# A change to a kernel

A Trainium2 kernel in raw Bass. Each change is traced through the code before it is run; then its result is given, and at the end why.

## The inputs

From the reference program:

~~~python
D_MODEL = 1024
BATCH = 1
SEQ = 256
DEPTH = 1
D_MIX = D_MODEL
ATTN_HEAD_DIM = 64
ATTN_HEADS = (D_MIX // 2) // ATTN_HEAD_DIM
ATTN_KV_HEADS = 2
ATTN_WIDTH = ATTN_HEADS * ATTN_HEAD_DIM
ATTN_KV_WIDTH = ATTN_KV_HEADS * ATTN_HEAD_DIM
WINDOW = 128
BLOCK = 128
ROPE_THETA = 10000.0
GLA_HEADS = 4
GLA_WIDTH = D_MIX - ATTN_WIDTH
GLA_DV = GLA_WIDTH // GLA_HEADS
GLA_DK = GLA_DV // 2
GLA_QK_WIDTH = GLA_HEADS * GLA_DK
GLA_GATE_RANK = 16
GLA_GATE_TAU = 16.0
GLA_CHUNK = 64
D_FF = 2816
PLE_DIM = 256
EPS = 1e-6
IN_SIZES = (ATTN_WIDTH, ATTN_KV_WIDTH, ATTN_KV_WIDTH,
            GLA_QK_WIDTH, GLA_QK_WIDTH, GLA_WIDTH, GLA_GATE_RANK, GLA_WIDTH)
D_IN = sum(IN_SIZES)
DEPTH_2 = 2
N_AB_LAYERS = (DEPTH_2 + 1) // 2
N_C_LAYERS = DEPTH_2 // 2
M_HEADS = 4
M_QK_DIM = 64
M_V_DIM = 128
M_CHUNK = 64
GATE_SOFTCAP = 15.0
G_HEADS = 4
G_K_DIM = 128
G_V_DIM = 128
G_CHUNK = 64
SHORT_CONV = 4
C_HEADS = 8
C_K_DIM = D_MODEL // C_HEADS
C_V_DIM = D_MODEL // C_HEADS
C_CHUNK = 32
def setup_inputs(seed=0):
    out = dict(first_inputs(seed))
    for name, value in second_inputs(seed + 1).items():
        if name != "x":
            out[name + "_2"] = value
    return out
def setup_inputs(seed=0):
    import zlib
    import numpy as np
    out = dict(_drawn_inputs(seed))
    spreads = {}
    factors = {'q_norm': 6.104,
     'k_norm': 5.215,
     'attn_sinks': 31.34,
     'ple_gate_norm': 3.801,
     'ffn_conv_b_2': 2.739}
    for name, (base, spread) in spreads.items():
        noise = np.random.default_rng([zlib.crc32(name.encode()), seed]).standard_normal(out[name].shape)
        drawn = base * np.exp(spread * noise) if base else spread * noise
        out[name] = __import__('jax').numpy.asarray(drawn.astype(out[name].dtype))
    for name, factor in factors.items():
        out[name] = (out[name] * factor).astype(out[name].dtype)
    return out
~~~

## The kernel

This version passes the check below. Parts that the changes do not touch are left out, as marked.

~~~python
from contextlib import ExitStack
import numpy as np
import concourse.bass as bass
from concourse import mybir
F32 = mybir.dt.float32
F32R = mybir.dt.float32r
U32 = mybir.dt.uint32
ALU = mybir.AluOpType
ACT = mybir.ActivationFunctionType
AX_X = mybir.AxisListType.X
P = 128
SEQ = 256
NT = SEQ // P
D = 1024
# ... lines 15 to 25 left out
PARTS = [("ffn0", 3 * GROUPS), ("mix0", 10), ("mix0o", 4), ("ffn1", 3 * GROUPS), ("emb", 1), ("ple", 4),
         ("ab", 15), ("abo", 4), ("ffn2", 3 * GROUPS), ("hg", 16), ("hgo", 4), ("ffn3", 3 * GROUPS)]
# ... lines 28 to 49 left out
class Steps:
# ... lines 51 to 57 left out
    def did(self, engine, name):
        assert name not in self.made, name
        self.count[engine] = self.count.get(engine, 0) + 1
        self.made[name] = (f"{engine}_done", self.count[engine])
        return self.sem(f"{engine}_done"), 1
    def after(self, name):
        if self.numbered is None:
            return self.sem("pe_done"), 1
        s, n = self.numbered[name]
        return self.sem(s), n
def build(nc, A, out, numbered, stop=None):
    const_at, _ = shape_constants()
    ctx = ExitStack()
    with ctx:
        steps = Steps(nc, ctx, numbered)
        after = steps.after
# ... lines 74 to 82 left out
        hidh = sb("hidh", [P, 2, 2, SEQ], F32R)
# ... lines 84 to 88 left out
        zero_r = sb("zero_r", [P, P], F32R)
        arena = sb("arena", [P, 13824])
        psum = ctx.enter_context(nc.psum_tensor("psum", [P, 8, BANK], F32))
# ... lines 92 to 100 left out
        def bank(b, a=0, n=BANK):
            return psum[:, b, a:a + n]
# ... lines 103 to 129 left out
        GAINS = [("ffn0", [A["ffn1_norm"][0]], "ffn0.n11"), ("mix0", [A["mix_norm"][0]], "mix0.n11"),
                 ("ffn1", [A["ffn2_norm"][0]], "ffn1.n11"), ("emb", [A["ple_norm"][0]], "emb.e1"),
                 ("ple", [A["ple_gate_norm"][0]], "ple.n11"),
                 ("ab", [ng[0, 0]], "ab.n11"), ("abh", [A["ab_m_norm_2"][0], A["ab_g_norm_2"][0]], "ab.last"),
                 ("abp", [ng[0, 1]], "abo.p11"),
                 ("ffn2", [ng[0, 2]], "ffn2.n11"), ("ffn2p", [ng[0, 3]], "ffn2.p11"),
                 ("hg", [ng[1, 0]], "hg.n11"), ("hgh", [A["c_norm_2"][0]], "hg.last"), ("hgp", [ng[1, 1]], "hgo.p11"),
                 ("ffn3", [ng[1, 2]], "ffn3.n11"), ("ffn3p", [ng[1, 3]], "ffn3.p11")]
# ... lines 138 to 141 left out
        def pool_gain(pool, name):
            n, _ = gain_at[name]
# ... lines 144 to 160 left out
        FFN = SWIGLU + CONVFF
# ... lines 162 to 173 left out
        def sp_gate_up(sp, s, i, n, g):
            wg, wu, _ = FFN[n]
# ... lines 176 to 204 left out
        def split_hi(act, p, shape=(4, 512), i=0):
# ... lines 206 to 209 left out
            r, hi, _ = piece_of(p, shape)
            nc.scalar.activation(hi, r, ACT.Copy).then_inc(hi_done, 1)
        def split_lo(dve, p, shape=(4, 512), i=0):
# ... lines 213 to 218 left out
        def three(pe_out, sh, sl, mh, ml, start, stop):
            nc.tensor.matmul(pe_out, sh, mh, start=start, stop=False, skip_group_check=True)
            nc.tensor.matmul(pe_out, sh, ml, start=False, stop=False, skip_group_check=True)
            return nc.tensor.matmul(pe_out, sl, mh, start=False, stop=stop, skip_group_check=True)
        def pe_turn(pe, X, t, b, to, tile, ready):
            pe.wait_ge(*after(ready))
            for c in range(4):
                last = nc.tensor.transpose(bank(to, c * P, P), tile[:, t, b * BANK + c * P:b * BANK + c * P + P], ident)
# ... lines 227 to 230 left out
        def act_turn(act, X, t, b, at):
            src, hi, _ = turned(t, b, at)
# ... lines 233 to 249 left out
        ADD = {"ffn0": 0.5, "mix0o": 1.0, "ffn1": 0.5}
        POST = {"abo": "abp", "ffn2": "ffn2p", "hgo": "hgp", "ffn3": "ffn3p"}
        TILE_FIRST = ("mix0", "ple", "ab")
# ... lines 253 to 257 left out
        def turn_bank(X, t, b):
            return (4 if X == "hg" else 0) + 2 * t + b
# ... lines 260 to 272 left out
        def act_between(act, prev, X):
# ... lines 274 to 277 left out
            def gate(t, b):
                act.wait_ge(*product_ready(prev, t, b))
                nc.scalar.activation(cut(sgm, t, b), bank(2 * t + b), ACT.Sigmoid).then_inc(*steps.did("act", f"ple.g{t}{b}"))
# ... lines 281 to 285 left out
            if prev != "ple":
# ... lines 287 to 304 left out
            elif X in TILE_FIRST:
                if prev == "ple":
# ... lines 307 to 310 left out
                if prev != "ple":
                    act_rstd(act, X, "ss", 0)
                if prev == "ple":
                    gate(1, 0)
                first_pieces(split_hi, act, X, (2,))
                if prev != "ple":
                    squares(1, 0)
                turn(0, 0)
                if prev == "ple":
                    gate(1, 1)
                if X == "ple":
                    act.wait_ge(used, 2 * first_slot["ple"])
                turn(0, 1)
                if prev == "ple":
                    squares(1, 0)
                first_pieces(split_hi, act, X, (3,))
                squares(1, 1)
                if prev != "ple":
# ... lines 329 to 362 left out
        def pool_between(pool, prev, X):
            if prev != "ple":
# ... lines 365 to 369 left out
                nc.gpsimd.tensor_scalar(m, total[:, 2 * t:2 * t + 1], EPS, None, ALU.add).then_inc(*steps.did("pool", f"{X}.ssm{t}"))
                pool.wait_ge(*after(f"{X}.ss{t}1"))
                pool.wait_ge(*after(f"{X}.ssm{t}"))
                nc.gpsimd.tensor_tensor(m, m, total[:, 2 * t + 1:2 * t + 2], ALU.add).then_inc(*steps.did("pool", f"{X}.ssn{t}"))
                pool.wait_ge(*after(f"{X}.ssn{t}"))
                nc.gpsimd.tensor_tensor(m, m, half_power[:, 0:1], ALU.pow).then_inc(*steps.did("pool", f"{X}.ssr{t}"))
        def dve_between(dve, prev, X):
            post = prev in POST
            def product_gain(t, b):
                g = gain_of(dve, POST[prev])
                dve.wait_ge(*after(f"{prev}.ps{t}{b}"))
                nc.vector.tensor_tensor(cut(nrm, t, b), bank(2 * t + b), g[:, b * BANK:b * BANK + BANK], ALU.mult)\
                    .then_inc(*steps.did("dve", f"{prev}.p{t}{b}"))
            def gated(t, b):
                dve.wait_ge(*after(f"ple.g{t}{b}"))
                nc.vector.tensor_tensor(cut(sgm, t, b), cut(sgm, t, b), cut(emb, t, b), ALU.mult).then_inc(*steps.did("dve", f"ple.m{t}{b}"))
            def add(t, b):
                hh = cut(h, t, b)
                if prev in ADD:
                    dve.wait_ge(*product_ready(prev, t, b))
                    last = nc.vector.scalar_tensor_tensor(hh, bank(2 * t + b), ADD[prev], hh, ALU.mult, ALU.add)
                elif post:
                    dve.wait_ge(*after(f"{prev}.psr{t}"))
                    dve.wait_ge(*after(f"{prev}.p{t}{b}"))
                    last = nc.vector.scalar_tensor_tensor(hh, cut(nrm, t, b), row_sums(prev)[1][:, t:t + 1], hh, ALU.mult, ALU.add)
                else:
                    gated(t, b)
                    dve.wait_ge(*after(f"ple.m{t}{b}"))
                    last = nc.vector.tensor_tensor(hh, hh, cut(sgm, t, b), ALU.add)
                last.then_inc(*steps.did("dve", f"{prev}.h{t}{b}"))
            def normed(t, b):
                g = gain_of(dve, X)
                dve.wait_ge(*after(f"{X}.ssr{t}"))
                nc.vector.scalar_tensor_tensor(cut(nrm, t, b), cut(h, t, b), row_sums(X)[1][:, t:t + 1],
                                               g[:, b * BANK:b * BANK + BANK], ALU.mult, ALU.mult)\
                    .then_inc(*steps.did("dve", f"{X}.n{t}{b}"))
            def turn(t, b):
                dve_turn(dve, X, t, b, turn_bank(X, t, b))
            if post:
                product_gain(0, 0)
                product_gain(0, 1)
                add(0, 0)
                add(0, 1)
                if X:
                    normed(0, 0)
                    normed(0, 1)
                product_gain(1, 0)
                add(1, 0)
                product_gain(1, 1)
                add(1, 1)
                if X:
                    turn(0, 0)
            elif X in TILE_FIRST:
                add(0, 0)
                add(0, 1)
                normed(0, 0)
                normed(0, 1)
                add(1, 0)
                first_pieces(split_lo, dve, X, (2,))
# ... lines 429 to 437 stand in the diff
                return
            elif prev == "x":
                normed(0, 0)
                normed(0, 1)
                normed(1, 0)
                normed(1, 1)
                for t, b in BANKS:
                    turn(t, b)
                return
            else:
                add(0, 0)
                add(0, 1)
                normed(0, 0)
                normed(0, 1)
                add(1, 0)
                add(1, 1)
                turn(0, 0)
            if X:
                normed(1, 0)
                normed(1, 1)
                turn(1, 0)
                turn(0, 1)
                turn(1, 1)
        EARLY_TURN = {"ffn0": 2, "mix0o": 2, "ffn1": 2, "ple": 3}
        def pe_turn_first(pe, X):
            for b in range(2):
                pe_turn(pe, X, 0, b, turn_bank(X, 0, b), nrm, f"{X}.n0{b}")
# ... lines 465 to 490 stand in the diff
                    if k % 2 == 0:
                        wait_turned(pe, X, k // 2)
                    piece(1, k)
        def wait_turned(pe, X, b):
            pe.wait_ge(*after(f"{X}.xl1{b}"))
        def pe_piece(pe, p, hi, lo, start, i=0, tile=None):
            pe.wait_ge(lo_done, p + 1 + 2 * RING * i)
            wh, wl = weights(p, 1, D)
            for t, b in BANKS:
                if tile in (None, t):
                    tok, col = slice(t * P, t * P + P), slice(b * BANK, b * BANK + BANK)
                    last = three(bank(2 * t + b), hi[:, tok], lo[:, tok], wh[:, 0, col], wl[:, 0, col], start=start, stop=False)
            if tile != 0:
                last.then_inc(used, 1)
        def pe_last_pieces(pe, X, p, parts, split=(), ready={}):
            following = dict(steps_of).get(X)
            early = EARLY_TURN.get(X) if following else None
            rest = [n for n in range(len(parts)) if n not in split]
            order = [(0, b, n) for b in range(2) for n in split]
            order += [(0, b, n) for b in range(2) for n in rest]
            order += [(1, b, n) for b in range(2) for n in range(len(parts))]
            waited = set()
            for t, b, n in order:
                if n not in waited:
                    waited.add(n)
                    if n in ready:
                        pe.wait_ge(*ready[n])
                    pe.wait_ge(lo_done, p + n + 1)
                if (t, b, n) == (1, 1, early):
                    pe_turn_first(pe, following)
                hi, lo = parts[n]
                tok, col = slice(t * P, t * P + P), slice(b * BANK, b * BANK + BANK)
                wh, wl = weights(p + n, 1, D)
                last = three(bank(2 * t + b), hi[:, tok], lo[:, tok], wh[:, 0, col], wl[:, 0, col],
                             start=False, stop=(n == len(parts) - 1))
                if (t, b) == (1, 1):
                    last.then_inc(used, 1)
                elif n == len(parts) - 1:
                    last.then_inc(*steps.did("pe", f"{X}.acc{t}{b}"))
        def pe_out(pe, part, k, tile=None):
            if k == 0 and tile is None:
                wait_turned(pe, part, 0)
            pe_piece(pe, 2 * first_slot[part] + k, xh[:, k, :], xl[:, k, :], k == 0, tile=tile)
        def pe_out_last(pe, part):
            wait_turned(pe, part, 1)
            first = 4
            for k in range(4, first):
                pe_out(pe, part, k)
            pe_last_pieces(pe, part, 2 * first_slot[part] + first, [(xh[:, k, :], xl[:, k, :]) for k in range(first, 8)])
        def pe_unit(pe, p, rows=(), columns=(), shape=(4, 512), which=(0, 1, 2, 3), tile=None):
            for k in which:
                pe.wait_ge(lo_done, p + k + 1)
                wh, wl = weights(p + k, shape[0] // 2, shape[1])
                for kk in range(2):
                    kc = 2 * k + kk
                    for c0, c1, outs, starts in rows:
                        for t in range(NT) if tile is None else (tile,):
                            tok = slice(t * P, t * P + P)
                            last = three(outs[t], xh[:, kc, tok], xl[:, kc, tok], wh[:, kk, c0:c1], wl[:, kk, c0:c1],
# ... lines 550 to 579 left out
        def pe_down(pe, n, g, q, p, i):
            pe.wait_ge(hid_lo, g + n * GROUPS + 1)
            for c in range(2):
                pe_piece(pe, p + c, hidh[:, q, c, :], hidl[:, q, c, :], False, i)
        def pe_ffn(pe, n):
# ... lines 585 to 588 left out
            for b in range(4):
                nc.tensor.matmul(bank(b), zero_r[:, :], xh[:, 0:2, :], start=True, stop=True, skip_group_check=True)
# ... lines 591 to 603 left out
            pe_last_pieces(pe, X, b + 10, [(hidh[:, q, c, :], hidl[:, q, c, :]) for q in (1, 0) for c in range(2)],
# ... lines 605 to 607 left out
        def act_hidden(act, n, g, q, p, i):
            G0 = n * GROUPS
            first = isinstance(g, int) and g == 0
            act.wait_ge(used, p + 2 * RING * i - (0 if first else 2))
# ... lines 612 to 645 left out
        def act_hid_hi(act, n, g, q, p, i):
# ... lines 647 to 649 left out
            nc.scalar.activation(hidh[:, q], hp[:, q], ACT.Copy).then_inc(hid_hi, 1)
        def dve_hid_lo(dve, n, g, q):
            dve.wait_ge(hid_hi, g + n * GROUPS + 1)
            nc.vector.tensor_tensor(hidl[:, q], hp[:, q], hidh[:, q].bitcast(F32), ALU.subtract).then_inc(hid_lo, 1)
        def act_ffn(act, n, following):
# ... lines 655 to 681 left out
            first_pieces(split_hi, act, following, (0, 1))
            if n == 1:
                act_turn_p(act)
        def dve_ffn(dve, n, following):
# ... lines 686 to 712 left out
            first_pieces(split_lo, dve, following, (0, 1))
# ... lines 714 to 717 left out
        def more_pieces(split, eng, st):
            if st in ("ple", "ab"):
                first_pieces(split, eng, st, (4, 5))
        def first_pieces(split, eng, st, which):
            for k in which if st in stages else ():
                if st in ("ple", "ab"):
                    first, shape = (2 * first_slot["emb"], (2, D)) if st == "ple" else (2 * first_slot["ab"], (8, 16))
                    split(eng, first + k, shape if k < 2 else (4, 512) if st == "ab" else (2, D))
                else:
                    split(eng, 2 * first_slot[st] + k)
# ... lines 728 to 742 left out
        PROJ = {
            "mix0": [unit(w_in, (AQ, AK)), unit(w_in, (AK, GK)), unit(w_in, (GK, GV), (GR, GO)),
# ... lines 745 to 747 left out
            "ple": wide(w_ple),
            "abo": wide(A["ab_w_out_2"][0]),
            "hgo": wide(A["c_w_out_2"][0]),
            "ab": [[((8, 16), [((ALL, ALL, slice(8 * m, 8 * m + 8)), ab_in.rearrange("(k p) n -> p k n", p=P)[:, :, a:a + 8])
# ... lines 752 to 754 left out
            "hg": [unit(c_in, (n, n + 512)) for n in (1024, 0, 1536, 512, 2048, 3072, 3584, 2560)],
# ... lines 756 to 775 left out
        def pe_a_proj(pe):
            X = "mix0"
# ... lines 778 to 785 left out
        def act_a_rows(act):
            act.wait_ge(used, piece_at("mix0", 2))
# ... lines 788 to 963 left out
        def act_g_q(act):
            act.wait_ge(used, piece_at("mix0", 2))
            nc.scalar.activation(gq, bank(4), ACT.Copy, scale=0.125).then_inc(*steps.did("act", "g.q"))
        def dve_g_k(dve):
            dve.wait_ge(used, piece_at("mix0", 3))
            nc.vector.tensor_copy(gk, bank(5)).then_inc(*steps.did("dve", "g.k"))
            nc.vector.tensor_copy(glrT, psum[0:16, 6, 0:256]).then_inc(*steps.did("dve", "g.rT"))
        def pe_g_v(pe, which):
            pe.wait_ge(*after("a.kn"))
            pe_unit(pe, piece_at("mix0", 3), rows=[(0, 512, [bank(3), bank(7)], (True, True))], which=which)
        def act_g_v(act):
            act.wait_ge(used, piece_at("mix0", 4))
# ... lines 976 to 978 left out
        def pe_g_gate(pe, which):
            pe.wait_ge(*after("g.v1"))
            pe_unit(pe, piece_at("mix0", 4), rows=[(0, 512, [bank(3), bank(7)], (True, True))], which=which)
        def pe_g_alpha(pe):
            pe.wait_ge(*after("g.rT"))
            for c in range(2):
                last = nc.tensor.matmul(bank(6, c * 256, 256), gate_up[:, c * P:c * P + P], glrT, start=(c == 0), stop=True,
                                        skip_group_check=True)
# ... lines 987 to 1006 left out
                part = slice(c * 256, c * 256 + 256)
                nc.vector.tensor_tensor_scan(gb[:, part], ones.broadcast_to([P, 256]), la[:, part], 0.0, ALU.mult, ALU.add)\
                    .then_inc(*steps.did("dve", f"g.cum{c}"))
            dve.wait_ge(*after("g.cum1"))
            nc.vector.tensor_scalar(gb, gb, 1.0 / 16.0, None, ALU.mult).then_inc(*steps.did("dve", "g.b"))
        def dve_level_x(dve, X, n, half, b, e, ready):
            blocks = lambda a: a.rearrange("p (m r) -> p m r", r=2 * half)
            left, right = slice(0, half), slice(half, 2 * half)
            for name in ready:
                dve.wait_ge(*after(name))
            ref = blocks(b)[:, :, half - 1:half].broadcast_to([P, b.shape[1] // (2 * half), half])
            nc.vector.tensor_tensor(blocks(e)[:, :, right], blocks(b)[:, :, right], ref, ALU.subtract)\
                .then_inc(*steps.did("dve", f"{X}.x{n}r"))
            nc.vector.tensor_tensor(blocks(e)[:, :, left], ref, blocks(b)[:, :, left], ALU.subtract)\
                .then_inc(*steps.did("dve", f"{X}.x{n}"))
        def dve_level_l(dve, X, n, half, q, k, e, l, ready=()):
            blocks = lambda a: a.rearrange("p (m r) -> p m r", r=2 * half)
            left, right = slice(0, half), slice(half, 2 * half)
            for name in ready:
                dve.wait_ge(*after(name))
            dve.wait_ge(*after(f"{X}.e{n}"))
            nc.vector.tensor_tensor(blocks(l)[:, :, right], blocks(q)[:, :, right], blocks(e)[:, :, right], ALU.mult)\
                .then_inc(*steps.did("dve", f"{X}.l{n}r"))
            nc.vector.tensor_tensor(blocks(l)[:, :, left], blocks(k)[:, :, left], blocks(e)[:, :, left], ALU.mult)\
                .then_inc(*steps.did("dve", f"{X}.l{n}"))
        def act_level(act, X, n, e):
            act.wait_ge(*after(f"{X}.x{n}"))
            nc.scalar.activation(e, e, ACT.Exp).then_inc(*steps.did("act", f"{X}.e{n}"))
        ALL_LEVELS = [P] + LEVELS
        BANKS2 = ((4, 5), (6, 7))
        G_ORDER = [8, 0, 1, 2, 3, 4, 5, 6, 7]
        def pe_g_step(pe, s):
            n = G_ORDER[s]
            for name in (("a.pT11", "a.pT20"), ("a.pT21", "g.sil1"))[s] if s < 2 else (f"g.put{G_ORDER[s - 2]}",):
                pe.wait_ge(*after(name))
            if n < len(ALL_LEVELS):
                pe.wait_ge(*after(f"g.l{n}"))
                l = r = g_l[n % 2]
            else:
                l, r = gk, gq
            for c in range(2):
                if n == 0:
                    for par in range(2):
                        part = slice(64 * par, 64 * par + 64)
                        last = nc.tensor.matmul(bank(BANKS2[s % 2][par], c * P, P), l[part, c * 256:c * 256 + P],
                                                r[part, c * 256 + P:c * 256 + 256], start=True, stop=True)
                    continue
                for t in range(NT):
                    tok = slice(c * 256 + t * P, c * 256 + t * P + P)
                    for par in range(2):
                        part = slice(64 * par, 64 * par + 64)
                        last = nc.tensor.matmul(bank(BANKS2[s % 2][par], (2 * c + t) * P, P), l[part, tok], r[part, tok],
                                                start=True, stop=True)
            last.then_inc(*steps.did("pe", f"g.P{n}"))
        def pe_g_levels(pe):
            for s in range(1, len(G_ORDER)):
                pe_g_step(pe, s)
                if s == 2:
                    for t in range(NT):
# ... lines 1066 to 1071 stand in the diff
            dve.wait_ge(*after(f"g.P{n}"))
            if n == 0:
                nc.vector.tensor_copy(g_cross, psum[:, b:b + 2, 0:256]).then_inc(*steps.did("dve", "g.put0"))
                return
            dve.wait_ge(*after({8: "g.at0", 1: "g.put8"}.get(n, f"g.put{n - 1}")))
            eight = lambda a: a.rearrange("p (k n) -> p k n", k=8)
            at, new = g_at.rearrange("p q n -> p (q n)"), psum[:, b:b + 2, :].rearrange("p q n -> p (q n)")
            if n == 8:
                mask = ident.bitcast(U32).unsqueeze(1).broadcast_to([P, 8, P])
                nc.vector.copy_predicated(eight(at), mask, eight(new)).then_inc(*steps.did("dve", "g.put8"))
                return
            half = ALL_LEVELS[n]
            right = lambda a: a.rearrange("p (k m r) -> p k m r", k=8, r=2 * half)[:, :, :, half:]
            mask = cst(f"level{half}").rearrange("p (m r) -> p m r", r=2 * half)[:, :, half:]
            mask = mask.bitcast(U32).unsqueeze(1).broadcast_to([P, 8, P // (2 * half), half])
            nc.vector.copy_predicated(right(at), mask, right(new)).then_inc(*steps.did("dve", f"g.put{n}"))
        def dve_g_exponents(dve, n):
            dve_level_x(dve, "g", n, ALL_LEVELS[n], gb, g_e[n % 2], [f"g.l{n - 2}"] if n >= 2 else ["g.b"])
        def dve_g_decayed(dve, n):
            ready = [f"g.P{n - 2}"] if n >= 2 else ["a.eT21"] if n == 1 else ["g.q"]
            dve_level_l(dve, "g", n, ALL_LEVELS[n], gq, gk, g_e[n % 2], g_l[n % 2], ready)
        def dve_g_levels(dve):
            levels = len(ALL_LEVELS)
            for n in range(2, levels):
                dve_g_put(dve, n - 1)
                dve_g_decayed(dve, n)
                if n + 2 < levels:
                    dve_g_exponents(dve, n + 2)
                if n in (3, 4):
                    dve_turn(dve, "mix0o", n - 3, 0, n - 3)
                if n in (5, 6):
                    out_splits(split_lo, dve, "mix0o", (n - 5,))
            for s in (levels - 1, levels):
                dve_g_put(dve, s)
        def act_g_levels(act):
            for n in range(2, len(ALL_LEVELS)):
                act_level(act, "g", n, g_e[n % 2])
                if n == 3:
                    for t in range(NT):
                        act_turn(act, "mix0o", t, 0, t)
                if n >= 3:
                    out_splits(split_hi, act, "mix0o", (n - 3,) if n < 7 else ())
        def act_g_gate(act):
            act.wait_ge(used, piece_at("mix0o", 0))
            act.wait_ge(*after("a.eT21"))
            for t, b in ((0, 3), (1, 7)):
                nc.scalar.activation(sil[:, t, :], bank(b), ACT.Silu).then_inc(*steps.did("act", f"g.sil{t}"))
            log_exp_table()
        def pe_g_out(pe):
            pe.wait_ge(*after(f"g.put{len(ALL_LEVELS) - 1}"))
            pe.wait_ge(*after("g.v1"))
            for t in range(NT):
                for hd in range(4):
                    par, c = hd % 2, hd // 2
                    o = bank(4 + t, hd * P, P)
                    last = nc.tensor.matmul(o, g_at[:, par, (2 * c + t) * P:(2 * c + t) * P + P], gv[:, t, hd * P:hd * P + P],
                                            start=True, stop=(t == 0))
                    if t == 1:
                        last = nc.tensor.matmul(o, g_cross[:, par, c * P:c * P + P], gv[:, 0, hd * P:hd * P + P],
# ... lines 1131 to 1150 left out
        def sp_mix0(sp):
            sp_proj(sp, "mix0")
# ... lines 1153 to 1182 left out
        def act_mix0(act):
            M = lambda u: piece_at("mix0", u)
# ... lines 1185 to 1213 left out
            first_pieces(split_hi, act, "ffn1", (0, 1))
        def dve_mix0(dve):
            M = lambda u: piece_at("mix0", u)
# ... lines 1217 to 1249 left out
            first_pieces(split_lo, dve, "ffn1", (0, 1))
# ... lines 1251 to 1255 left out
        def act_turn_p(act):
            act.wait_ge(*after("emb.T"))
            act.wait_ge(used, tail_at(2 * first_slot["ffn1"]) + 8)
# ... lines 1259 to 1263 left out
        def pe_ple(pe):
# ... lines 1265 to 1274 left out
            pe_between(pe, "ple", lambda t, k: pe_out(pe, "ple", k, tile=t))
            pe_out_last(pe, "ple")
        def made(t):
            return psum[:, 4 + 2 * t:6 + 2 * t, :]
        def act_ple(act):
            total = emb_sums[0]
            act.wait_ge(used, 2 * first_slot["ple"])
# ... lines 1282 to 1284 left out
            out_splits(split_hi, act, "ple", range(4, 8))
            act.wait_ge(*after("emb.ss1"))
            first_pieces(split_hi, act, "ab", (0, 1))
# ... lines 1288 to 1293 left out
        def dve_ple(dve):
            _, r = emb_sums
# ... lines 1296 to 1300 left out
            out_splits(split_lo, dve, "ple", (4, 5, 6, 7))
            first_pieces(split_lo, dve, "ab", (0, 1))
        ab_p = {"small": 2 * first_slot["ab"]}
# ... lines 1304 to 1316 left out
        m_den, m_ss, m_r, k_ss, k_r, q_ss, q_r, d_ss, d_r = (few.take(8) for _ in range(9))
        exa, glast, kdecay, eg1, beg = (few.take(4) for _ in range(5))
# ... lines 1319 to 1355 left out
        def pe_ab_first(pe):
            def piece(t, k):
                if k == (0 if t else 2):
                    if t == 1:
                        wait_turned(pe, "ab", 1)
                    for m in range(2):
                        pe.wait_ge(lo_done, ab_p["small"] + m + 1)
                        wh, wl = weights(ab_p["small"] + m, 4, 16)
                        for kk in range(4):
                            kc = 4 * m + kk
                            tok = slice(t * P, t * P + P)
                            last = three(bank(7, t * 16, 16), xh[:, kc, tok], xl[:, kc, tok], wh[:, kk, :], wl[:, kk, :],
                                         start=(kc == 0 and t == 0), stop=(kc == KC - 1))
                        if t == 1:
                            last.then_inc(used, 1)
                pe_unit(pe, ab_p["mv"], rows=[(0, 512, [bank(0), bank(1)], (True, True))], which=(k,), tile=t)
            pe_between(pe, "ab", piece)
# ... lines 1373 to 1409 left out
        def pe_gate_sums(pe):
# ... lines 1411 to 1414 left out
            nc.tensor.matmul(bank(7, 0, 8), upper, l[:, 0, :], start=True, stop=True, skip_group_check=True)
            nc.tensor.matmul(bank(7, 8, 4), ones_sq, l[:, 0, 0:4], start=False, stop=False, skip_group_check=True)
            nc.tensor.matmul(bank(7, 8, 4), upper, l[:, 1, 0:4], start=False, stop=True, skip_group_check=True)
            nc.tensor.matmul(bank(7, 12, 4), upper, l[:, 1, 4:8], start=False, stop=True, skip_group_check=True)\
                .then_inc(*steps.did("pe", "gate.cum"))
            for x in range(4):
                lf = [l[:, t, x:x + 1].broadcast_to([P, P]) for t in range(NT)]
                o = lambda t: bank(4 + x // 2, (x % 2) * 256 + t * P, P)
                nc.tensor.matmul(o(0), lf[0], upper, start=(x % 2 == 0), stop=True, skip_group_check=True)
                nc.tensor.matmul(o(1), lf[0], ones_sq, start=False, stop=False, skip_group_check=True)
                last = nc.tensor.matmul(o(1), lf[1], upper, start=False, stop=True, skip_group_check=True)
            last.then_inc(*steps.did("pe", "gate.rowm"))
            pe.wait_ge(*after("gate.col"))
            for t in range(NT):
                for x in range(4):
                    last = nc.tensor.matmul(bank(6 + t, x * P, P), l[:, t, 4 + x:5 + x].broadcast_to([P, P]), upper,
                                            start=(x == 0), stop=True, skip_group_check=True)
# ... lines 1432 to 1549 left out
        def pool_delta(pool):
# ... lines 1551 to 1557 left out
            for name, a, at, done in (("m.sig", arena[:, 9216:10240], 0, "m.sigg"), ("d.gate", gtmp, 512, "ab.last")):
# ... lines 1559 to 1604 left out
            pe.wait_ge(*after("dXT"))
            for t in range(NT):
                for x in range(4):
                    last = nc.tensor.transpose(bank(4 + t, x * P, P), tok_head(dXT)(t, x), ident)
            last.then_inc(*steps.did("pe", "dX.T"))
        def act_delta_start(act):
            for name, dst, b in (("dN", dN, 0), ("dX", dX, 4)):
                act.wait_ge(*after(f"{name}.T"))
                nc.scalar.activation(by_t(dst), psum[:, b:b + 2, :], ACT.Copy).then_inc(*steps.did("act", name))
        def solved(n, t):
            return f"dX.{n}{t}"
        def pe_delta_level(pe, n, part):
            for t in range(NT):
                if part == 0:
                    for name in ("dN", "dX") if n == 0 else (f"dXTn{n - 1}{t}",):
                        pe.wait_ge(*after(name))
                    for x in range(4):
                        last = nc.tensor.matmul(bank(t, x * P, P), tok_head(dN)(t, x), tok_head(dXT)(t, x), start=True, stop=True)
                    last.then_inc(*steps.did("pe", f"dV.p{n}{t}"))
                    continue
                pe.wait_ge(*after(f"dV{n}{t}"))
                if n > 0:
                    pe.wait_ge(*after(f"dXn{n - 1}{t}"))
                for x in range(4):
                    last = nc.tensor.matmul(bank(2 + t, x * P, P), tok_head(dX)(t, x), tok_head(dV)(t, x), start=True, stop=True)
                last.then_inc(*steps.did("pe", f"dXT.p{n}{t}"))
                if n < len(SOLVE) - 1:
                    for x in range(4):
                        last = nc.tensor.matmul(bank(4 + t, x * P, P), tok_head(dV)(t, x), tok_head(dX)(t, x), start=True, stop=True)
                    last.then_inc(*steps.did("pe", f"dX.p{n}{t}"))
        def dve_delta_level(dve, n):
            four = lambda a: a.rearrange("p (k n) -> p k n", k=4)
            mask = cst(f"level{SOLVE[n]}").unsqueeze(1).broadcast_to([P, 4, P])
            half = lambda a, t: a[:, t * 512:t * 512 + 512]
            for t in range(NT):
                dve.wait_ge(*after(f"dV.p{n}{t}"))
                nc.vector.tensor_tensor(four(half(dV, t)), four(bank(t)), mask, ALU.mult).then_inc(*steps.did("dve", f"dV{n}{t}"))
            for t in range(NT):
                dve.wait_ge(*after(f"dXT.p{n}{t}"))
                if n > 0:
                    dve.wait_ge(*after(f"dXTn{n - 1}{t}"))
                nc.vector.tensor_tensor(half(dXT, t), half(dXT, t), bank(2 + t), ALU.subtract).then_inc(*steps.did("dve", f"dXTn{n}{t}"))
                if n < len(SOLVE) - 1:
                    dve.wait_ge(*after(f"dX.p{n}{t}"))
                    nc.vector.tensor_tensor(half(dX, t), half(dX, t), bank(4 + t), ALU.subtract).then_inc(*steps.did("dve", f"dXn{n}{t}"))
        def four_heads(pe, b, lhs, rhs, name):
            for x in range(4):
                last = nc.tensor.matmul(bank(b, x * P, P), lhs(x), rhs(x), start=True, stop=True)
            last.then_inc(*steps.did("pe", name))
        head = lambda a: lambda x: a[:, x * P:x * P + P]
        def pe_delta_out(pe):
            n = len(SOLVE) - 1
            pe.wait_ge(*after(f"dXTn{n}0"))
            four_heads(pe, 0, head(dXT[:, 0:512]), head(vb[:, 0:512]), "d.u0p")
            pe.wait_ge(*after("d.u0"))
            pe.wait_ge(*after("d.kdec"))
            four_heads(pe, 1, head(krow[:, 0:512]), head(u0), "d.Sp")
            four_heads(pe, 5, head(dat[:, 0:512]), head(u0), "d.o0p")
            pe.wait_ge(*after("d.S"))
# ... lines 1664 to 1671 stand in the diff
            four = lambda a: a.rearrange("p (k n) -> p k n", k=4)
            dve.wait_ge(*after("kdecay"))
            dve.wait_ge(*after("kT2.T"))
            nc.vector.tensor_tensor(four(krow[:, 0:512]), four(krow[:, 0:512]), kdecay.unsqueeze(2).broadcast_to([P, 4, P]), ALU.mult)\
                .then_inc(*steps.did("dve", "d.kdec"))
            dve.wait_ge(*after("eg1"))
            nc.vector.tensor_tensor(beg, eg1, gbeta[:, 4:8], ALU.mult).then_inc(*steps.did("dve", "beg"))
        def dve_delta_out(dve):
            four = lambda a: a.rearrange("p (k n) -> p k n", k=4)
            wide = lambda a: a.unsqueeze(2).broadcast_to([P, 4, P])
            dve.wait_ge(*after("d.u0p"))
            nc.vector.tensor_copy(u0, bank(0)).then_inc(*steps.did("dve", "d.u0"))
            dve.wait_ge(*after("d.Sp"))
            nc.vector.tensor_copy(dS, bank(1)).then_inc(*steps.did("dve", "d.S"))
            for t in range(NT):
                dve_turn(dve, "abo", t, 0, 6 + t)
            out_splits(split_lo, dve, "abo", (2,))
            dve.wait_ge(*after("d.kSp"))
            dve.wait_ge(*after("beg"))
            nc.vector.tensor_tensor(four(u1), four(bank(2)), wide(beg), ALU.mult).then_inc(*steps.did("dve", "d.ks"))
            dve.wait_ge(*after("d.ks"))
            nc.vector.tensor_tensor(u1, vb[:, 512:1024], u1, ALU.subtract).then_inc(*steps.did("dve", "d.rhs"))
            m = mix[:, 1, 512:1024]
            dve.wait_ge(*after("d.qSp"))
            nc.vector.tensor_tensor(four(m), four(bank(3)), wide(eg1), ALU.mult).then_inc(*steps.did("dve", "d.qs"))
            dve.wait_ge(*after("d.u1p"))
            nc.vector.tensor_copy(u1, bank(0)).then_inc(*steps.did("dve", "d.u1"))
            nc.vector.tensor_copy(mix[:, 0, 512:1024], bank(5)).then_inc(*steps.did("dve", "d.o0"))
            dve.wait_ge(*after("d.o1p"))
            dve.wait_ge(*after("d.qs"))
            nc.vector.tensor_tensor(m, m, bank(4), ALU.add).then_inc(*steps.did("dve", "d.o1"))
            out_splits(split_lo, dve, "abo", (3,))
            dve.wait_ge(*after("d.osq"))
            nc.vector.tensor_reduce(d_ss, d_sq.rearrange("p (k d) -> p k d", d=P), AX_X, ALU.add).then_inc(*steps.did("dve", "d.ss"))
            out_splits(split_lo, dve, "abo", (4,))
            dve.wait_ge(*after("d.r"))
            m4 = mix[:, :, 512:1024].rearrange("p t (k d) -> p t k d", k=4)
            nc.vector.tensor_tensor(m4, m4, spread_heads(d_r), ALU.mult).then_inc(*steps.did("dve", "d.n"))
            dve.wait_ge(*after("d.n"))
            dve.wait_ge(*after("ab.last"))
            for t in range(NT):
                nc.vector.tensor_tensor(mix[:, t, 512:1024], mix[:, t, 512:1024], gtmp[:, t * 512:t * 512 + 512], ALU.mult)\
                    .then_inc(*steps.did("dve", f"abo.n{t}"))
        def pe_ab(pe):
            pe_ab_first(pe)
            pe_gate_sums(pe)
            pe_conv_unit(pe, "dk", ["mvE"])
            pe_m_scores(pe)
            pe_conv_unit(pe, "dq", ["dx", "glast"])
            pe_m_out(pe)
            pe_conv_unit(pe, "dv", ["dk.c0"])
            pe_rows(pe, "dk", ["dk.y", "m.h"])
            pe_rows(pe, "dq", ["dq.y"])
            pe.wait_ge(*after("dq.c0"))
            pe_unit(pe, ab_p["mo"], rows=[(0, 512, [bank(6), bank(7)], (True, True))])
            pe_rows(pe, "dv", ["dv.y"])
            pe_cols(pe, "kT2.T", krow, 4, ["krow"])
            pe_cols(pe, "kbT.T", kb, 6, ["kb", "m.sig"])
            pe_cols(pe, "qT2.T", qrow, 2, ["qrow"])
            dg_piece = lambda k: pe_unit(pe, ab_p["dg"], rows=[(0, 512, [bank(6), bank(7)], (True, True))], which=(k,))
# ... lines 1732 to 1735 left out
            for n in range(len(SOLVE)):
# ... lines 1737 to 1742 left out
                if n == 3:
                    for t in range(NT):
                        pe_turn(pe, "abo", t, 0, 6 + t, mix, "d.gate")
            pe_delta_out(pe)
            pe_turn_after(pe)
        def pe_turn_after(pe):
            for k in range(4):
                if k == 0:
                    pe.wait_ge(*after("d.u1"))
                if k == 3:
                    for t in range(NT):
                        pe_turn(pe, "abo", t, 1, 6 + t, mix, f"abo.n{t}")
                pe_out(pe, "abo", k)
            pe_out_last(pe, "abo")
        def act_ab(act):
# ... lines 1758 to 1796 left out
            out_splits(split_hi, act, "abo", (0, 1))
# ... lines 1798 to 1800 left out
            for t in range(NT):
                act_turn(act, "abo", t, 0, 6 + t)
            out_splits(split_hi, act, "abo", (2, 3, 4, 5))
# ... lines 1804 to 1806 left out
            for t in range(NT):
                act_turn(act, "abo", t, 1, 6 + t)
            out_splits(split_hi, act, "abo", (6, 7))
            first_pieces(split_hi, act, "ffn2", (0, 1))
        def dve_ab(dve):
# ... lines 1812 to 1857 left out
            for n in range(len(SOLVE)):
                dve_delta_level(dve, n)
                if n in (2, 3):
                    out_splits(split_lo, dve, "abo", (n - 2,))
            dve_delta_out(dve)
            out_splits(split_lo, dve, "abo", (5,))
            for t in range(NT):
                dve_turn(dve, "abo", t, 1, 6 + t)
            out_splits(split_lo, dve, "abo", (6, 7))
            first_pieces(split_lo, dve, "ffn2", (0, 1))
# ... lines 1868 to 1880 left out
        lb_d, lb, rest = (few.take(8) for _ in range(3))
        h_ss, h_r = (few.take(8), few.take(8)), (few.take(8), few.take(8))
        wide2 = lambda b: psum[:, b:b + 2, :].rearrange("p b n -> p (b n)")
        hu = lambda n: piece_at("hg", n)
# ... lines 1885 to 1889 left out
        LEAD = 2
        AFTER = [1, 1, 1, 2, 1, 2, 1, 1, 2, 1, 1, 1, 2, 1, 2, 2, 0, 0]
        H_STEPS = [(u, n) for u in range(2) for n in LEVEL_ORDER]
        def pieces_after(g):
            first = LEAD + sum(AFTER[:g])
            return [hu(2) + first + k for k in range(AFTER[g])] if g < len(AFTER) else []
# ... lines 1896 to 1936 left out
        def act_h_v(act, u):
            act.wait_ge(used, hu(HV[u]) + 4)
            act.wait_ge(*after("hg.T11"))
# ... lines 1940 to 1982 left out
        def dve_h_put(dve, g):
# ... lines 1984 to 1992 left out
            before = {8: f"{X}.at0", 1: f"{X}.put8"}.get(n, f"{X}.put{n - 1}")
# ... lines 1994 to 2040 left out
        def dve_h_out_gain(dve, u):
# ... lines 2042 to 2044 left out
            nc.vector.tensor_tensor(mix[:, :, 512 * u:512 * u + 512], psum[:, b:b + 2, :],
                                    g[:, 512 * u:512 * u + 512].unsqueeze(1).broadcast_to([P, NT, 512]), ALU.mult)\
                .then_inc(*steps.did("dve", "hg.last" if u else "ho0.g"))
        def dve_h_out_gate(dve, u, t):
            dve.wait_ge(*after("hg.last" if u else "ho0.g"))
# ... lines 2050 to 2056 left out
        def pe_hg(pe):
            pe_between(pe, "hg")
            for p in range(hu(0), hu(2) + LEAD):
                if p in (hu(0), hu(0) + 2):
                    wait_turned(pe, "hg", (p - hu(0)) // 2)
# ... lines 2062 to 2082 left out
        def act_hg(act):
# ... lines 2084 to 2125 left out
            first_pieces(split_hi, act, "ffn3", (0, 1))
        def dve_hg(dve):
# ... lines 2128 to 2175 left out
            first_pieces(split_lo, dve, "ffn3", (0, 1))
# ... lines 2177 to 2235 left out
        STAGES = ["ffn0", "mix0", "ffn1", "ple", "ab", "ffn2", "hg", "ffn3"]
        stages = STAGES[:STAGES.index(stop) + 1] if stop else STAGES
        ENDS = dict(zip(STAGES, ["ffn0", "mix0o", "ffn1", "ple", "abo", "ffn2", "hgo", "ffn3"]))
        steps_of = list(zip(["x"] + [ENDS[st] for st in stages], stages + [None]))
        LATE = {"x": (0, 1, 2, 3), "mix0o": (2, 3), "abo": (2, 3), "ffn2": (2, 3), "hgo": (2, 3)}
# ... lines 2241 to 2243 left out
        def _(sp):
            sp.dma_start(h[:, 0, :], A["x"][0, 0:P, :]).then_inc(x_in[0], 16)
            for st in stages:
                if st.startswith("ffn"):
                    sp_ffn(sp, int(st[3]))
                elif st == "mix0":
                    sp_mix0(sp)
                else:
                    for part in {"ple": ("emb", "ple"), "ab": ("ab", "abo"), "hg": ("hg", "hgo")}[st]:
# ... lines 2253 to 2260 left out
        def _(pool):
# ... lines 2262 to 2265 left out
            for prev, st in steps_of:
# ... lines 2267 to 2271 left out
                elif st in ("mix0", "ffn1", "ffn3"):
                    next_gain(pool, gains)
                elif st in ("ffn2", "hg"):
                    next_gain(pool, gains)
                    next_gain(pool, gains)
                if st == "mix0":
                    pool_mix0(pool)
                if st == "ple":
# ... lines 2280 to 2282 left out
                if st == "ab":
                    pool_ab(pool, gains)
                if st == "hg":
                    pool_hg(pool, gains)
        @block.scalar
        def _(act):
            act_loads(act)
            act.wait_ge(*after("eps_col"))
            for prev, st in steps_of:
                act_between(act, prev, st)
                first_pieces(split_hi, act, st, LATE.get(prev, ()))
                if st and st.startswith("ffn"):
                    act_ffn(act, int(st[3]), following[st])
                if st == "mix0":
                    act_mix0(act)
                if st == "ple":
                    act_ple(act)
                if st == "ab":
                    act_ab(act)
                if st == "hg":
                    act_hg(act)
        @block.vector
        def _(dve):
            nc.vector.memset(zero_r[:, :].bitcast(F32), 0.0).then_inc(*steps.did("dve", "zero_r"))
            nc.vector.memset(ones, 1.0).then_inc(*steps.did("dve", "ones"))
            nc.vector.memset(eps_col, EPS).then_inc(*steps.did("dve", "eps_col"))
            for prev, st in steps_of:
                dve_between(dve, prev, st)
                first_pieces(split_lo, dve, st, LATE.get(prev, ()))
                if st and st.startswith("ffn"):
                    dve_ffn(dve, int(st[3]), following[st])
                if st == "mix0":
                    dve_mix0(dve)
                if st == "ple":
                    dve_ple(dve)
                if st == "ab":
                    dve_ab(dve)
                if st == "hg":
                    dve_hg(dve)
        @block.tensor
        def _(pe):
            pe.wait_ge(ident_in, 16)
            pe.wait_ge(*after("ones"))
            for st in stages:
                if st.startswith("ffn"):
                    pe_ffn(pe, int(st[3]))
                if st == "mix0":
                    pe_mix0(pe)
                if st == "ple":
                    pe_ple(pe)
                if st == "ab":
                    pe_ab(pe)
                if st == "hg":
                    pe_hg(pe)
        return steps.made
def kernel(**inputs):
# ... lines 2339 to 2350 left out
    _, numbering = program(None)
    nc, _ = program(numbering)
    r = _run(nc, [arrays], core_ids=[0])
    return r.results[0]["out_0"]
~~~

## The check

Each version is built for the chip and then run in the instruction-level simulator with its race detector on. The run must end, and the outputs must be finite and agree with the reference within bounds. A version can fail by a data race, a semaphore race, a deadlock, NaN or inf, wrong values, a read of memory that it has not written, or a refusal by the build. The simulator fills memory that was never written with NaN and refuses most reads of bytes that still belong to an earlier tile.

## Change 1, to the kernel above

~~~diff
--- before.py
+++ after.py
@@ -429,9 +429,12 @@
                 turn(0, 0)
                 add(1, 1)
                 turn(0, 1)
+                if X != "mix0":
+                    first_pieces(split_lo, dve, X, (3,))
                 normed(1, 0)
                 normed(1, 1)
-                first_pieces(split_lo, dve, X, (3,))
+                if X == "mix0":
+                    first_pieces(split_lo, dve, X, (3,))
                 more_pieces(split_lo, dve, X)
                 turn(1, 0)
                 turn(1, 1)
@@ -465,26 +468,41 @@
         def pe_turn_second(pe, X):
             for b in range(2):
                 pe_turn(pe, X, 1, b, turn_bank(X, 1, b), nrm, f"{X}.n1{b}")
+        IDLE_TURN = {"ffn1": 13, "ffn2": 20, "hg": 20, "ffn3": 20}
+        IDLE_TURNED = {"ffn1": 3, "ffn2": 2, "hg": 2, "ffn3": 2}
+        IDLE_BANK = {"hg": (6, 2)}
+        def pe_idle_products(pe, n, to):
+            for _ in range(n):
+                nc.tensor.matmul(bank(to), zero_r[:, :], hidh[:, 0, :, :], start=True, stop=True, skip_group_check=True)
         def pe_between(pe, X, piece=None):
             prev = dict((st, p) for p, st in steps_of)[X]
             if prev not in EARLY_TURN:
                 pe_turn_first(pe, X)
             if X == "ple":
+                pe.wait_ge(*after("ple.xl01"))
+                piece(0, 0)
+                piece(0, 1)
                 pe_turn_second(pe, X)
-                pe.wait_ge(*after("ple.xl01"))
-                for k in range(4):
-                    piece(0, k)
+                piece(0, 2)
+                piece(0, 3)
                 wait_turned(pe, X, 1)
                 for k in range(4):
                     piece(1, k)
                 return
             if piece:
+                if X == "ab":
+                    pe_idle_products(pe, 6, 4)
                 pe.wait_ge(*after(f"{X}.xl00"))
                 piece(0, 0)
+                if X == "ab":
+                    pe_idle_products(pe, 6, 4)
                 piece(0, 1)
                 pe.wait_ge(*after(f"{X}.xl01"))
                 piece(0, 2)
+            first, second = IDLE_BANK.get(X, (4, 4))
+            pe_idle_products(pe, IDLE_TURN.get(X, 0), first)
             pe_turn_second(pe, X)
+            pe_idle_products(pe, IDLE_TURNED.get(X, 0), second)
             if piece:
                 piece(0, 3)
                 for k in range(4):
@@ -1066,6 +1084,8 @@
                         pe_turn(pe, "mix0o", t, 0, t, mix, "a.mix1")
                 if s in (6, 7):
                     pe_out(pe, "mix0o", s - 6)
+                elif s in (2, 3, 4, 5):
+                    pe_idle_products(pe, 4, 3)
         def dve_g_put(dve, s):
             n = G_ORDER[s]
             b = BANKS2[s % 2][0]
@@ -1664,8 +1684,11 @@
             pe.wait_ge(*after(f"dXTn{n}1"))
             four_heads(pe, 2, lambda x: head_tok(kT2)(1, x), head(dS), "d.kSp")
             four_heads(pe, 3, lambda x: head_tok(qT2)(1, x), head(dS), "d.qSp")
+            wait_turned(pe, "abo", 0)
+            pe_idle_products(pe, 6, 6)
             pe.wait_ge(*after("d.rhs"))
             four_heads(pe, 0, head(dXT[:, 512:1024]), head(u1), "d.u1p")
+            pe_idle_products(pe, 2, 6)
             pe.wait_ge(*after("d.u1"))
             four_heads(pe, 4, head(dat[:, 512:1024]), head(u1), "d.o1p")
         def dve_delta_prep(dve):
~~~

### Trace

1. Hunks in order.
 - `dve_between`: for X other than "mix0", `first_pieces(split_lo, dve, X, (3,))` moves ahead of `normed(1, 0)`; touches `hi_done`/`lo_done`.
 - `pe_between`, ple: `piece(0, 0)` and `piece(0, 1)` now precede `pe_turn_second`; banks 0 to 3.
 - `pe_idle_products`: zero matmuls reading `zero_r` and `hidh[:, 0]`. Bank 4 in ab, ffn1, ffn2 and ffn3; banks 6 then 2 in hg.
 - `pe_g_levels`: four idle products into bank 3 at s = 2..5.
 - `pe_delta_out`: a new `wait_turned(pe, "abo", 0)`, then 6 and 2 idle products into bank 6.

2. Hunk 1: does the earlier split make DVE wait on something that needs `normed(1, 0)`? The split of piece 3 needs ACT's piece 3. ACT issues `first_pieces(split_hi, act, X, (3,))` before `squares(1, 1)`. `normed(1, 0)` waits `ssr1`, which Pool forms from `ss11`, so it already depended on ACT's piece 3. ACT's own predecessors there are `turn(0, 1)`, which needs `n01`, and, when prev is ple, gate(1,1) and squares(1,0), which needs `h10`. All of these are earlier on DVE than the new position. Any ring wait in the unseen body of `split_lo` is on `used`. Pieces 4 and 5 had to pass theirs before `turn(1, 0)`, while PE increments no `used` between its first tile-0 piece and tile 1 (`if tile != 0`). Piece 3 needs no more than they do. No cycle arises.

3. Does the move alter the meaning of `lo_done` counts? DVE's order was 2, 3, 4, 5 and still is; only normed instructions change sides. `steps.did` numbers are rebuilt in each trace. The counts agree.

4. Hunk 2, ple: PE waits `ple.xl01`, then `lo_done` for ple pieces 0 and 1. For "ple", `first_pieces` counts from emb's slot, so index 2 is ple piece 0 and index 3 is ple piece 1. Index 2 is split after `add(1, 0)`. Index 3 is now split before `normed(1, 0)`. In the old DVE order index 3 came after `normed(1, 1)`, still without needing a PE transpose, so PE would only have been late. Pieces 2 and 3 (indexes 4 and 5, from `more_pieces`) stay after `pe_turn_second`; they are split before DVE's `turn(1, 0)`. No deadlock.

5. Banks in ple: `piece(0, k)` writes banks 0 and 1, where `turn_bank` put tile 0's transposes. The readers are ACT and DVE turns of (0,0) and (0,1); `ple.xl01` is the last of them on DVE and follows the hi copy. Tile 1's transposes go to banks 2 and 3 after `n10` and `n11`, which follow `add(1, 0)` and `add(1, 1)`, the last readers of the ffn1 product there. `xh` for k = 0..3 comes from b = 0, so it is complete.

6. Operands of the new matmul: `zero_r` is F32R [128,128]. `hidh[:, 0, :, :]` is F32R [128,2,256], 512 columns, into one fp32 bank. That is the same form as `nc.tensor.matmul(bank(b), zero_r[:, :], xh[:, 0:2, :], ...)`. The TensorE page allows 512 moving columns.

7. Was `hidh` written before its first read? ffn0 is not in `IDLE_TURN`. The first idle call is in mix0, after ffn0's `act_hid_hi`, and PE waited on `hid_lo` for the last groups, with `hid_lo` behind `hid_hi`. `zero_r` is set before "ones", which PE waits on first. Finite times zero gives zero. Whether an unseen stage borrows `hidh` as scratch is not printed; its declaration is its own `sb`.

8. WAR on `hidh`: could ACT overwrite it in ffn1 while PE's idle products still read? The first `act_hidden` waits `act.wait_ge(used, p + ... - 0)`, so on gate/up products. These use the transposed tile 1, hence follow `pe_between` on PE. The PSUM and TensorE pages say matmuls complete in program order. So the idle reads are finished by then.

9. ab, bank 4, 6 + 6 products, the first six before the `ab.xl00` wait. The old content is emb's `made(0)`, banks 4 and 5. Does anyone still read it? DVE's use of `r` and the emb gain lies in left-out lines 1296 to 1300, ahead of `out_splits(split_lo, dve, "ple", (4, 5, 6, 7))`. PE waited `lo_done` for those pieces in `pe_last_pieces`. ACT's square sums precede `r`, which DVE consumes. So reads end first, as far as the lines show. The ple products and gates use banks 0 to 3 only, and ab's transposes 2 and 3. The next bank-4 use is `rowm`, with `start=(x % 2 == 0)`, on PE.

10. ffn1, ffn2, ffn3 into bank 4. Before ffn1, bank 4 held `pe_g_out` tile 0. Its reader feeds mix0o, whose turned halves PE waited on in `wait_turned(pe, part, 1)`. Before ffn2, bank 4 held `d.o1p`, read by `d.o1`, which leads to `abo.n1`, waited on by `pe_turn` in `pe_turn_after`. Before ffn3, bank 4's readers lead likewise through hgo's turned operand, though those lines are mostly left out. The ffn turns use banks 0 to 3, so no reader meets a write in bank 4.

11. hg: `turn_bank` gives 4, 5 for tile 0 and 6, 7 for tile 1. The 20 products go to bank 6. Tile 0's turns read banks 4 and 5, a different bank. Bank 6's earlier content was ffn2's gate/up, consumed before the last `hid_lo` that PE awaited. Then the transposes overwrite bank 6. The two later products go to bank 2, not 6, so tile 1's transposes are safe from them. Bank 2 holds ffn2's product (1,0): readers are ACT's square sum and `product_gain(1, 0)`. `pe_turn_second` waited `hg.n10` and `hg.n11`, which follow `add(1, 0)`, which waits both `psr1` and `p10`. Both readers are done.

12. mix0, bank 3 at s = 2, 3, 4, 5. Bank 3 held the gate, read by ACT as `g.sil0`. `pe_g_step` at s = 1 waits `g.sil1`, issued after sil0 on ACT's FIFO. At s = 2 the tile turns wait `a.mix1`, so the attention is finished too, and they use banks 0 and 1. The level scores use 4 to 7. At s = 6, `pe_out(pe, "mix0o", 0)` starts bank 3 with start=True, clearing whatever bits the idle products set. At s = 7 k = 1 accumulates, with no idle call between. Values hold.

13. `pe_delta_out`: does `wait_turned(pe, "abo", 0)` deadlock? `abo.xl10` comes from DVE's `dve_turn` loop directly after `d.S`, before its wait on `d.kSp`. PE has issued kSp and qSp already. The matching ACT turn cannot need `d.u1p`, since DVE needed that turn before `d.rhs`, on which `d.u1p` waits. The transposes themselves were issued at n == 3.

14. Bank 6 there: its readers are ACT's hi and DVE's lo for tile 0. xl00 precedes xl10 on DVE, so the new wait closes both. The two products after `d.u1p` meet no new reader; the next writer is `pe_turn` at k == 3, on PE. Delta uses banks 0 to 5.

15. Weighing: every overwritten bank has a printed wait behind its last reader, except where emb, hgo and some mix0 readers are left out, and there the printed dependencies point the same way. The riskiest access is the bank 6 write in `pe_delta_out`, closed by `wait_turned(pe, "abo", 0)`; next is ab's early bank 4 write, closed by ple's `lo_done` waits. A pass is forecast.

Verdict before the run: it passes the check (chance of passing: 85 in 100).

### Result

The version passed the check. It also gave the right result on a Trainium2 chip.

## Why change 1 passed

A near version failed with a data race:

~~~text
PsumBankConflict: PSUM bank conflict (core 0): PE WRITE(psum) and the earlier DVE READ(psum) both use PSUM bank 7, partitions 0-31, and nothing orders them: the earlier instruction is DVE instruction #200 and engine PE is only synchronized with DVE instructions through #199.
Prior Instruction I-3176 : DVE TensorCopy wait:S[pe_done]>=24 out=[dt.float32@arena_set+8320:[[13824, 128], [1, 512]]] in=[dt.float32@psum_set+3072:[[4096, 128], [512, 2], [1, 256]]]  update:S[dve_done]++1
[cut]
~~~

From that version to this one:

~~~diff
--- before.py
+++ after.py
@@ -1086,5 +1086,5 @@
                     pe_out(pe, "mix0o", s - 6)
                 elif s in (2, 3, 4, 5):
-                    pe_idle_products(pe, 4, 7)
+                    pe_idle_products(pe, 4, 3)
         def dve_g_put(dve, s):
             n = G_ORDER[s]
~~~

The place most easily broken is the filler at s = 2 in `pe_g_levels`. `pe_g_step(pe, 2)` waits `g.put8` (`G_ORDER[s - 2]` is 8); `g.put0` is waited for only at s = 3. At s = 1 the products went to `BANKS2[1]`, banks 6 and 7, which DVE empties by `nc.vector.tensor_copy(g_cross, psum[:, b:b + 2, 0:256])`.

The near version wrote `pe_idle_products(pe, 4, 7)`. Its message names that TensorCopy: input offset 3072 is 6 × 512, with two banks of 256 columns. PE is synchronised only through DVE #199, and the copy is #200. So PE writes bank 7 while it may still be read. The PSUM page calls two engines on one bank and quadrant at once an error.

`pe_idle_products(pe, 4, 3)` avoids this. Bank 3's printed last reader is `g.sil0`. At s = 1 PE waits for `g.sil1`, which stands later in ACT's strict FIFO, and the turns at s = 2 wait for `a.mix1`. `pe_out` restarts bank 3 at s = 6 with `k == 0`, after the last filler at s = 5, so no sum is lost.

As far as the lines are printed, the other fillers follow waits behind their banks' readers, such as `wait_turned(pe, "abo", 0)` for bank 6.

The trace in hindsight. Step 12 decided it: `g.sil1` guards bank 3. Step 4's "still without needing a PE transpose" is false: `turn(0, 0)` and `turn(0, 1)` stood before piece 3, and only tile 1's transposes are not needed. Step 2 lists ACT's predecessors without `act.wait_ge(used, 2 * first_slot["ple"])`, and ties `squares(1, 0)` to prev "ple" alone, though the other branch also issues it before piece 3. Its "which Pool forms" is likely wrong for X "ple", where `act_rstd` is printed for the first tile. Step 9 places ab's transposes in banks 2 and 3, which holds for tile 1 only: `turn_bank` puts tile 0's in banks 0 and 1, and bank 4 is clear of both. Steps 2, 8, 9, 10 and 11 rested partly on left-out lines. The pass on simulator and chip settles the doubts about bank 4, bank 6 in hg and the reordered splits for this run.

To carry over. When filler matmuls are added to a PE loop that alternates PSUM banks, check, trip by trip, that PE's waits before the filler already cover the last reader of the filler's bank; a wait that comes one trip later does not.
